# A change to a kernel

A Trainium2 kernel in raw Bass. Each change is traced through the code before it is run; then its result is given, and at the end why.

## The inputs

From the reference program:

~~~python
D_MODEL = 1024
BATCH = 1
SEQ = 512
DEPTH = 1
DEC_BATCH = 8
DEC_SEQ = 1
PAST_LEN = 1024
PAGE_SIZE = 128
D_RNN = D_MODEL
LRU_BLOCKS = 16
LRU_BW = D_RNN // LRU_BLOCKS
CONV_W = 4
LRU_C = 8.0
N_HEADS = 8
HEAD_DIM = 64
N_KV = 2
GROUP = N_HEADS // N_KV
D_Q = N_HEADS * HEAD_DIM
D_KV = N_KV * HEAD_DIM
ROPE_DIM = HEAD_DIM // 4
ROPE_THETA = 500000.0
CMP_LEN = 32
CMP_STRIDE = 16
CMP_HID = 256
SLC_BLOCK = 64
N_SEL = 16
WINDOW = 512
Q_BLOCK = 64
N_EXPERTS = 32
TOP_K = 4
D_FF = D_MODEL
SWIGLU_LIMIT = 7.0
SWIGLU_ALPHA = 1.702
EPS = 1e-6
NEG = -1e30
BIG = 1e30
kernel_name = 'hawk_nsa_moe_step'
~~~

The reference program's inputs, by name, type and shape:

~~~text
x_prompt: float32 [1, 512, 1024]
x_sample: float32 [8, 1, 1024]
page_table: int32 [8, 8]
cache_k_cmp: float32 [1, 80, 128, 2, 64]
cache_v_cmp: float32 [1, 80, 128, 2, 64]
cache_k_slc: float32 [1, 80, 128, 2, 64]
cache_v_slc: float32 [1, 80, 128, 2, 64]
cache_k_win: float32 [1, 8, 512, 2, 64]
cache_v_win: float32 [1, 8, 512, 2, 64]
state_h: float32 [1, 8, 1024]
state_conv: float32 [1, 8, 3, 1024]
g_mix: float32 [1, 1024]
w_in: float32 [1, 1024, 5400]
conv_w: float32 [1, 4, 1024]
conv_b: float32 [1, 1024]
lru_wa: float32 [1, 16, 64, 64]
lru_ba: float32 [1, 16, 64]
lru_wx: float32 [1, 16, 64, 64]
lru_bx: float32 [1, 16, 64]
lru_lambda: float32 [1, 1024]
g_q: float32 [1, 64]
g_k_cmp: float32 [1, 64]
g_k_slc: float32 [1, 64]
g_k_win: float32 [1, 64]
cmp_pos_k: float32 [1, 32, 64]
cmp_w1_k: float32 [1, 32, 64, 256]
cmp_w2_k: float32 [1, 256, 64]
cmp_pos_v: float32 [1, 32, 64]
cmp_w1_v: float32 [1, 32, 64, 256]
cmp_w2_v: float32 [1, 256, 64]
w_proj_a: float32 [1, 1024, 1024]
w_proj_b: float32 [1, 512, 1024]
w_out: float32 [1, 1024, 1024]
g_ffn: float32 [1, 1024]
router_w: float32 [1, 1024, 32]
router_b: float32 [1, 32]
exp_w_up: float32 [1, 32, 1024, 2048]
exp_b_up: float32 [1, 32, 2048]
exp_w_down: float32 [1, 32, 1024, 1024]
exp_b_down: float32 [1, 32, 1024]
~~~

## The kernel

This version passes the check below. Parts that the changes do not touch are left out, as marked.

~~~python
from contextlib import ExitStack
import itertools
import math
import numpy as np
import concourse.bass as bass
from concourse import mybir
ALU = mybir.AluOpType
ACT = mybir.ActivationFunctionType
AX = mybir.AxisListType.X
F32 = mybir.dt.float32
I32 = mybir.dt.int32
U32 = mybir.dt.uint32
F32R = mybir.dt.float32r
P = 128
D = 1024
KD = D // P
NPR = 512
NSA = 8
NT = NPR + NSA
# ... lines 20 to 29 left out
NG = 4
# ... lines 31 to 35 left out
TC = QC + KVC + 3 * NH
# ... lines 37 to 44 left out
NE = 32
TOPK = 4
RT = 5
RN = P
# ... lines 49 to 52 left out
EPS = 1e-6
LIMIT = 7.0
# ... lines 55 to 61 stand in the diff
        self.eng, self.own, self.n, self.last = eng, own, {}, None
    def __call__(self, ins, sem=None):
        sem = self.own if sem is None else sem
# ... lines 65 to 67 left out
    def settle(self):
        self.eng.wait_ge(*self.last)
# ... lines 70 to 72 left out
def build(nc, d):
    ctx = ExitStack()
    with ctx:
# ... lines 76 to 87 left out
        slab, slab_r = both("slab", KD * TC)
# ... lines 89 to 93 left out
        qT_st, qT_r = both("qT", NG * NT)
        qT = qT_st[:, :].rearrange("p (g t) -> p g t", g=NG)
        kT_st, kT_r = both("kT", 3 * NT)
        kT = kT_st[:, :].rearrange("p (b t) -> p b t", b=3)
        oT_st, oT_r = both("oT", NG * NT)
        oT = oT_st[:, :].rearrange("p (g t) -> p g t", g=NG)
        ident = sb("ident", [P, P])
        SMALL = 1670
        small = sb("small", [P, SMALL])
        bank = ctx.enter_context(nc.psum_tensor("bank", [P, 8, 512], F32))
# ... lines 104 to 115 left out
        onesm = part(P)
# ... lines 117 to 129 left out
        lt = part(4 * KD).rearrange("p (x m) -> p x m", x=4)
        ssq = part(TT * NHN).rearrange("p (t h) -> p t h", t=TT)
        rsq = part(TT * NHN).rearrange("p (t h) -> p t h", t=TT)
        eps1 = part(1)
        stat = part(32)
        cbias = part(4)
        ovf = part(2)
# ... lines 137 to 211 left out
        PT = qf[:, 0:1024].rearrange("p (h k) -> p h k", h=2)
        OA = qf[:, 1024:1536].rearrange("p (g v e) -> p g v e", g=NG, v=NKV)
# ... lines 214 to 220 stand in the diff
        MH = [ring_r[:, 5 * SLOT + m * NT:5 * SLOT + (m + 1) * NT] for m in range(KD - 1)] + [wide_r[:, 2040:2040 + NT]]
# ... lines 222 to 234 stand in the diff
        rwt = qtf[:, 0:KD * NE].rearrange("p (k e) -> p k e", k=KD)
        rcon = qtf[:, 256:256 + 4 * NE + 128 + 8]
        rbias, iota_e, tri, gcol = rcon[:, 0:32], rcon[:, 32:64], rcon[:, 64:64 + RN], rcon[:, 64 + RN:64 + RN + KD]
        tokid = rcon[:, 200:200 + RT].bitcast(I32)
        m4 = qtf[:, 520:520 + RT * NE].rearrange("p (t e) -> p t e", t=RT)
        mx8 = qtf[:, 680:680 + RT * 8].rearrange("p (t k) -> p t k", t=RT)
        ix8 = qtf[:, 720:720 + RT * 8].rearrange("p (t k) -> p t k", t=RT)
        ixf = qtf[:, 760:760 + RT * 4].rearrange("p (t k) -> p t k", t=RT)
        gate = qtf[:, 780:780 + RT * 4].rearrange("p (t k) -> p t k", t=RT)
# ... lines 244 to 251 stand in the diff
        XHf, HHf = [slab_r[:, (2 + b) * D:(3 + b) * D].bitcast(F32) for b in (0, 2)]
        YR = [slab[:, (6 + b) * D:(7 + b) * D] for b in (0, 1)]
# ... lines 254 to 260 stand in the diff
        WH = [xn_r[:, 0:HALF], xn_r[:, HALF:2 * HALF], wide_r[:, 0:HALF], wide_r[:, HALF:2 * HALF],
              wide_r[:, 2 * HALF:3 * HALF], qT_r[:, 0:HALF]]
        WHf = [w.bitcast(F32) for w in WH]
        bias_raw = oT_st[:, 0:2 * D]
        bias_r = oT_r[:, 0:2 * D]
        trow = nc.dram_tensor("token_rows", (NT + P, D), F32).ap()
        table = nc.dram_tensor("slot_table", (NE * SLOTS, 2), I32).ap()
        S = {n: sem(n) for n in """
# ... lines 269 to 273 left out
            k_pages_in k_pages_in_pool v_pages_in v_pages_in_pool w2_in
            xs_hi xs_lo xp_hi xp_lo cs_done p1_copied gh_raw xp_ready vt_done cp_done pp_copied ghp_raw gh_gelu hrep_ready ck_done ck_copied ck_act
# ... lines 276 to 284 stand in the diff
        x_rows_in, t_out = ([sem(f"{n}{b}") for b in (0, 1)] for n in ("x_rows_in", "t_out"))
        y0_out = [sem(f"y0_out{b}") for b in range(3)]
# ... lines 287 to 303 left out
        def halves(pair, n=HN):
# ... lines 305 to 318 left out
        before = {}
# ... lines 320 to 337 left out
                return S["gate_done"], 2 * (j - 2 * KD) + 2
            return S["pa_done"], 2 * (j - 4 * KD) + 2
# ... lines 340 to 345 stand in the diff
        def page_numbers(eng, first):
            return [eng.value_load(pagetab[0:1, j:j + 1].bitcast(I32), min_val=0, max_val=d["n_phys"] - 1)
                    for j in range(first, first + HALF_PAGES)]
        @block.sync
        def _(sp):
# ... lines 351 to 420 left out
            sp.wait_ge(S["ovf_ready"], 1)
# ... lines 422 to 429 left out
        def _(pe):
            mm = pe.matmul
# ... lines 432 to 437 left out
            two_halves(3, onesm, xsq[:, 0, :], True, True).then_inc(S["x_summed"], 1)
# ... lines 439 to 461 left out
            for n, t in enumerate(TILES):
# ... lines 463 to 483 left out
                if n == 0:
                    pe.wait_ge(S["raw_used"], KD)
                    pe.sem_inc(S["tok_done"], 1)
# ... lines 487 to 681 left out
            def sample_compressed():
                pe.wait_ge(S["smp_dve"], 1)
                mm(bank[R, 1, :], qbd[:, :], ckT[:, :], start=True, stop=True).then_inc(S["smp_pe"], 1)
# ... lines 685 to 703 left out
            mm(bank[R, 1, 0:64], rmat[R, :], pgs[R, :], start=True, stop=True).then_inc(S["smp_pe"], 1)
# ... lines 705 to 792 left out
            pe.transpose(bank[0:HD, 0, 0:NROW], oS[R, :], ident[R, R]).then_inc(S["smp_pe"], 1)
# ... lines 794 to 807 left out
            def out_part(t, h, j):
# ... lines 809 to 811 left out
                elif j == 0:
                    pe.wait_ge(S["xm_ready"], 2 * t + h - 1)
# ... lines 814 to 818 left out
                if j == 1:
                    r.then_inc(S["wo_done"], 1)
            def turn_part(t, h):
                n = tile_rows(t)[1]
                pe.wait_ge(S["xm_ready"], 2 * t + h + 1)
                if t >= 1:
                    pe.wait_ge(S["t_copied"], 2 * t + h - 1)
# ... lines 826 to 828 left out
                r.then_inc(S["t_turned"], 1)
            def logits(t):
                n = tile_rows(t)[1]
                pe.wait_ge(S["t_copied"], 2 * t + 2)
                if 1 <= t < RT - 1:
                    pe.wait_ge(S["gd_copied"], t)
                out = bank[0:n, 0, 0:NE] if t == RT - 1 else bank[0:n, 4, t * NE:(t + 1) * NE]
# ... lines 836 to 867 stand in the diff
            out_part(0, 0, 1)
            out_part(0, 1, 0)
# ... lines 870 to 872 left out
            for t in range(1, RT):
                out_part(t, 0, 0)
                turn_part(t - 1, 1)
                if t >= 2:
                    down_bias(t - 2, 0)
                out_part(t, 0, 1)
                if t == 1:
                    pe.wait_ge(S["router_in"], ROUTER_IN)
                logits(t - 1)
# ... lines 882 to 899 stand in the diff
                    r = pe.transpose(bank[:, 6 + k // 4, (k % 4) * P:(k % 4 + 1) * P], GX[par][:, k * P:(k + 1) * P], ident[:, :])
                r.then_inc(S["x_turned"], 1)
            def turn_hidden(n, hf):
                pe.wait_ge(S["h_ready"], 2 * n + hf + 1)
                for f in range(4):
                    r = pe.transpose(bank[:, 6 + hf, f * P:(f + 1) * P], UU[hf][:, f * P:(f + 1) * P], ident[:, :])
                r.then_inc(S["h_turned"], 1)
            def up_chunk(n, c):
                pe.wait_ge(S["up_read"], 4 * n + c + 1)
                if c == 0:
                    pe.wait_ge(S["pick_set"], n + 1)
# ... lines 911 to 924 left out
            def down_half(n, c, h):
# ... lines 926 to 929 left out
                for f in range(2):
                    k = 4 * (c - 4) + 2 * h + f
                    for y in range(2):
                        cols = slice(y * 512, (y + 1) * 512)
                        for x, (a, w) in enumerate(((HH, wh), (HH, wl), (HL, wh))):
# ... lines 935 to 945 stand in the diff
                down_half(n, 4, 0)
                turn_hidden(n, 1)
                down_half(n, 4, 1)
                pe.wait_ge(S["hh_ready"], 2 * n + 2)
                pe.wait_ge(S["hl_ready"], 2 * n + 2)
                if following:
# ... lines 952 to 962 stand in the diff
            block_of(NE - 1, 1, False)
            pe.wait_ge(S["ovf_ready"], 1)
            most = pe.value_load(ovf[0:1, 1:2].bitcast(I32), min_val=0, max_val=NT)
            with pe.If(most > P):
                with pe.Fori(0, NE) as e:
# ... lines 968 to 971 left out
        def _(act):
# ... lines 973 to 975 left out
            for k in range(KD):
                if k % 2 == 0:
                    act.wait_ge(x_in[k // 2], 16)
                fn(xsq[:, k, :], xn[:, k, :], ACT.Square).then_inc(S["x_squared"], 1)
            act.wait_ge(S["x_summed"], 1)
            act.wait_ge(S["lam_ready"], 1)
            fn(split(rstd), halves(3), ACT.Sqrt, scale=1.0 / D, bias=eps1[:, 0:1]).then_inc(S["x_root"], 1)
            fn(lt[:, 1, :], lt[:, 0, :], ACT.Exp, scale=-1.0).then_inc(S["lam_exp"], 1)
# ... lines 984 to 999 left out
            for n, t in enumerate(TILES):
# ... lines 1001 to 1016 left out
                fn(rsq[0:m, t, :], ssq[0:m, t, :], ACT.Sqrt, scale=1.0 / HD, bias=eps1[0:m, 0:1]).then_inc(S["rs_root"], 1)
# ... lines 1018 to 1021 left out
            def gates_of(m):
# ... lines 1023 to 1026 left out
                fn(split(A[:, j, :]), halves(2), ACT.Tanh, scale=0.5, bias=hb[:, 0, m:m + 1]).then_inc(S["th_ready"], 1)
                act.wait_ge(S["i_done"], m + 1)
                fn(split(IX[:, j, :]), halves(3), ACT.Tanh, scale=0.5, bias=hb[:, 1, m:m + 1]).then_inc(S["ti_ready"], 1)
            def gate_tanh(j):
# ... lines 1031 to 1035 left out
                fn(out[:, h * HN:(h + 1) * HN], bank[:, 6 + h, 0:HN], ACT.Tanh, scale=0.5).then_inc(S["gate_out"], 1)
# ... lines 1037 to 1052 left out
            def roots(g):
                for j in range(4):
                    act.wait_ge(S["gap_ready"], 4 * g + j + 1)
                    fn(V[:, j, :], V[:, j, :], ACT.Sqrt, scale=0.25).then_inc(S["gap_root"], 1)
# ... lines 1057 to 1086 left out
            def exponentials(i):
# ... lines 1088 to 1096 left out
                for kv in range(NKV):
                    r = fn((PR if qt else PR0)[:, i % 2, kv, 0:n], bank[:, 2 * (i % 2) + kv, 0:n], ACT.Exp, scale=SCALE,
                           bias=stat[:, 4 * (i % 2) + kv:4 * (i % 2) + kv + 1],
                           accum_out=stat[:, 4 * (i % 2) + 2 + kv:4 * (i % 2) + 3 + kv])
# ... lines 1101 to 1153 left out
            def gelus(v):
                act.wait_ge(S["ghp_raw"], v + 1)
                act.wait_ge(S["gh_raw"], 4 * v + 4)
                for f in range(2):
                    bias = cbias[:, 2 * v + f:2 * v + f + 1]
                    fn(ghp[:, v, f, :], ghp[:, v, f, :], ACT.Gelu_apprx_tanh, bias=bias)
                    x = gh[:, v, f, :, :]
                    fn(x, x, ACT.Gelu_apprx_tanh, bias=bias).then_inc(S["gh_gelu"], 1)
            def compressed_exp(i):
                act.wait_ge(S["att_ce"], i + 1)
                fn(PRc[:, i, :], PRc[:, i, :], ACT.Exp, scale=SCALE).then_inc(S["att_cs"], 1)
# ... lines 1165 to 1189 left out
            fn(swc[R, :], swc[R, :], ACT.Exp, scale=SCALE, bias=stat[R, 8:9], accum_out=stat[R, 9:10]).then_inc(S["smp_act"], 1)
# ... lines 1191 to 1195 left out
            for j in range(2):
                act.wait_ge(S["att_pa"], NFULL + 1 + j)
                fn(kT[:, j, 0:512], bank[:, 6 + j, :], ACT.Copy).then_inc(S["att_ta"], 1)
            for b, src in ((0, sw[R, :]), (1, sww[R, 1:WIN])):
# ... lines 1200 to 1202 left out
                fn(src, src, ACT.Exp, scale=SCALE, bias=stat[R, o:o + 1], accum_out=stat[R, o + 1:o + 2]).then_inc(S["smp_act"], 1)
# ... lines 1204 to 1222 left out
            def turned_gates(t):
                n = tile_rows(t)[1]
                act.wait_ge(S["gd_turned"], t + 1)
                if t >= 1:
                    act.wait_ge(S["bd_done"], 2 * t)
                fn(gdT[0:NE, 0:n], bank[0:NE, 4, 256:256 + n], ACT.Copy).then_inc(S["gd_copied"], 1)
            def turned_part(t, h):
                n = tile_rows(t)[1]
                act.wait_ge(S["t_turned"], 2 * t + h + 1)
                if t >= 1:
                    act.wait_ge(S["lg_done"], t)
                fn(tT[:, 4 * h:4 * h + 4, 0:n], bank[:, 2 + h, :].rearrange("p (k t) -> p k t", k=4)[:, :, 0:n], ACT.Copy)\
                    .then_inc(S["t_copied"], 1)
# ... lines 1236 to 1249 stand in the diff
                x = ixf[0:n, t, :]
                fn(x, x, ACT.Exp, bias=stat[0:n, 2:3], accum_out=stat[0:n, 3:4]).then_inc(S["ex_done"], 1)
            def high_half(n, c, h):
                if h == 0:
                    act.wait_ge(ring_in[eslot[c]], 16 * n + 16 + ebase[c])
                act.wait_ge(S["half_used"], 12 * n + 2 * c + h + 7)
                fn(WH[(2 * c + h) % 6], ring[:, half_of(c, h)], ACT.Copy).then_inc(S["wh_ready"], 1)
            for t in range(RT):
                if t >= 1:
                    turned_part(t - 1, 1)
# ... lines 1260 to 1275 stand in the diff
                if t == 2:
# ... lines 1277 to 1288 stand in the diff
                fn(XH, bank[:, 6:8, :].rearrange("p b (k t) -> p (b k) t", k=4), ACT.Copy).then_inc(S["xh_ready"], 1)
            def gated(n, hf):
# ... lines 1291 to 1299 left out
            def block_of(n, par, following, gated_by_dve=True):
                high_half(n, 2, 1)
                high_half(n, 3, 0)
                gated(n, 0)
                high_half(n, 3, 1)
                high_half(n, 4, 0)
                high_half(n, 4, 1)
                turned_hidden(n, 0)
                high_half(n, 5, 0)
                gated(n, 1)
                high_half(n, 5, 1)
                if following:
                    high_half(n + 1, 0, 0)
                turned_hidden(n, 1)
                if following:
                    high_half(n + 1, 0, 1)
                    turned_rows(n + 1)
                    high_half(n + 1, 1, 0)
                    high_half(n + 1, 1, 1)
                    high_half(n + 1, 2, 0)
                act.wait_ge(S["rows_free"], n + 1)
                if gated_by_dve:
                    act.wait_ge(S["gate_set"], n + 1)
                act.wait_ge(S["half_used"], 12 * n + 24)
# ... lines 1324 to 1336 stand in the diff
            block_of(NE - 1, 1, False)
            act.wait_ge(S["ovf_ready"], 1)
            most = act.value_load(ovf[0:1, 1:2].bitcast(I32), min_val=0, max_val=NT)
            with act.If(most > P):
                with act.Fori(0, NE) as e:
# ... lines 1342 to 1346 left out
        def _(dve):
            v = nc.vector
            mine = Steps(dve, S["dve_steps"])
            def one(ins, sem=None):
                mine(ins, sem)
                mine.settle()
# ... lines 1353 to 1740 left out
            dve.sem_inc(S["hrep_ready"], 1)
# ... lines 1742 to 1788 left out
            v.tensor_copy(bias_r[2 * NE:P, :], ident[2 * NE:P, 0:1].to_broadcast([P - 2 * NE, 2 * D])).then_inc(S["bias_ready"], 1)
            dve.wait_ge(S["router_in"], ROUTER_IN)
            one(v.tensor_tensor(rwt, rwt, gcol.rearrange("p (k o) -> p k o", o=1).to_broadcast([P, KD, NE]), ALU.mult))
            def residual(t, h):
                n = tile_rows(t)[1]
                dve.wait_ge(S["wo_done"], 2 * t + h + 1)
                if h == 0:
                    dve.wait_ge(x_rows_in[t % 2], 16 * (t // 2 + 1))
                if t >= 3:
                    dve.wait_ge(y0_out[t % 3], 16)
                x = xm[0:n, t % 3, columns(h)]
# ... lines 1800 to 1813 stand in the diff
                dve.wait_ge(S["lg_done"], t + 1)
# ... lines 1815 to 1827 stand in the diff
                dve.wait_ge(S["ex_done"], t + 1)
                one(v.reciprocal(stat[N, 5:6], stat[N, 3:4]))
                one(v.tensor_scalar(gate[N, t, :], ixf[N, t, :], stat[N, 5:6], None, ALU.mult))
                if t >= 2:
                    dve.wait_ge(S["gd_turned"], t - 1)
                g = gd[t % 2][N, :]
                one(v.tensor_scalar(g, ohall[N, t, 0, :], gate[N, t, 0:1], None, ALU.mult))
# ... lines 1835 to 1845 stand in the diff
                mine(v.tensor_copy(pairs[N, t, :, 1], gate[N, t, :]))
                one(v.tensor_reduce(dst[N, t, :], x, AX, ALU.add))
                one(v.tensor_copy(dsti[N, t, :].bitcast(I32), dst[N, t, :]), S["ent_ready"])
            def first_rows(t, h):
# ... lines 1850 to 1899 stand in the diff
                                XHf.rearrange("p (k t) -> p k t", k=KD), ALU.subtract).then_inc(S["xl_ready"], 1)
            def gate_column(e, par):
                v.tensor_copy(entf[par][:, 1:2], entall[:, bass.ds(e, 1), 1:2].rearrange("p e x -> p (e x)")).then_inc(S["gate_set"], 1)
            def pick_expert(e):
                v.tensor_copy(pick_r, pick[:, bass.ds(e, 1)].to_broadcast([P, P])).then_inc(S["pick_set"], 1)
            def gate_part(n, hf):
                dve.wait_ge(S["half_used"], 12 * n + 4 * hf + 14)
                v.tensor_scalar(AA, bank[:, 2 * hf, :], LIMIT, None, ALU.min).then_inc(S["up_read"], 1)
            def hidden_part(n, hf):
                dve.wait_ge(S["half_used"], 12 * n + 4 * hf + 16)
                v.tensor_scalar(UU[hf], bank[:, 2 * hf + 1, :], LIMIT, -LIMIT, ALU.min, ALU.max).then_inc(S["up_read"], 1)
# ... lines 1911 to 1917 left out
            def lead(n, e):
                pick_expert(e)
                low_rows(n)
                for c in (0, 1):
# ... lines 1922 to 1931 stand in the diff
                hidden_part(n, 0)
# ... lines 1933 to 1938 stand in the diff
                hidden_part(n, 1)
# ... lines 1940 to 1957 stand in the diff
            block_of(NE - 2, NE - 2, True, 0)
            block_of(NE - 1, NE - 1, False, 1)
            dve.wait_ge(S["ovf_ready"], 1)
            most = dve.value_load(ovf[0:1, 1:2].bitcast(I32), min_val=0, max_val=NT)
# ... lines 1962 to 1967 left out
        def _(pool):
            dma = pool.dma_start
            dma(ident[:, :], d["ident"]).then_inc(S["ident_in"], 16)
            dma(pagetab[0:1, :].bitcast(I32), d["pages"]).then_inc(S["page_in"], 16)
            dma(gain.rearrange("p h c -> p (h c)"), d["gains"]).then_inc(S["gains_in"], 16)
            pool.wait_ge(S["qk_ready"], TT)
            dma(oT_st[:, 0:2 * KD * P], d["blockw"]).then_inc(S["bd_in"], 16)
            for t in range(TT):
                m = fraction(t)
                dma(d["o_kv"][t * P:t * P + m, :], kvraw[0:m, t, 0:KVC]).then_inc(S["kv_out"], 16)
            dma(d["o_vwin"][:, WIN - 1, :], kvraw[0:NSA, QT_N, VC + 2 * P:VC + 3 * P]).then_inc(S["kv_out"], 16)
            dma(table, d["table0"]).then_inc(S["table_in"], 16)
            dma(trow[NT:NT + P, :], d["zeros"]).then_inc(S["table_in"], 16)
            dma(d["y"][NT:NT + P, :], d["zeros"]).then_inc(S["table_in"], 16)
            pool.wait_ge(S["page_in"], 16)
            numbers = page_numbers(pool, HALF_PAGES)
            def second_pages(name, src, signal):
                for other in dict.fromkeys(before[name]):
                    pool.wait_ge(*frees[other])
                for i, number in enumerate(numbers, HALF_PAGES):
                    dma(chunk(name, 2)[:, i * P:(i + 1) * P], src[bass.ds(number * P, P), :]).then_inc(signal, 16)
            second_pages("xsk", d["k_cmp"], S["k_pages_in_pool"])
            dma(d["o_kwin"][:, :, 0:WIN - 1], d["k_win"][:, :, 1:WIN]).then_inc(S["outs_done"], 16)
            dma(d["o_vwin"][:, 0:WIN - 1, :], d["v_win"][:, 1:WIN, :]).then_inc(S["outs_done"], 16)
            pool.wait_ge(S["qk_dve"], TT)
            dma(d["o_kwin"][:, :, WIN - 1], kT[:, 2, NPR:NT], allow_slow_non_contiguous=True).then_inc(S["outs_done"], 16)
            pool.wait_ge(S["y_ready"], KD)
            dma(d["o_h"], hout).then_inc(S["outs_done"], 16)
            dma(d["o_pconv"], pconv).then_inc(S["outs_done"], 16)
            dma(d["o_sconv"], xps).then_inc(S["outs_done"], 16)
            pool.wait_ge(S["kv_out"], 16 * (TT + 1))
            dma(kvraw[:, 0:2, 0:384], d["w2"].rearrange("p (v c) -> p v c", v=2)).then_inc(S["w2_in"], 16)
# ... lines 2000 to 2003 left out
            dma(gffn[:, :], d["g_ffn"]).then_inc(S["router_in"], 16)
            dma(bdn[:, :], d["b_down"]).then_inc(S["router_in"], 16)
# ... lines 2006 to 2011 stand in the diff
                dma(d["y"][a:a + n, :], xm[0:n, t % 3, :]).then_inc(y0_out[t % 3], 16)
            def rows_in(t):
                a, n = tile_rows(t)
                dma(xr[0:n, t % 2, :], d["x_rows"][a:a + n, :]).then_inc(x_rows_in[t % 2], 16)
# ... lines 2016 to 2019 left out
            for x in (0, 1):
                dma(bias_raw[x * NE:(x + 1) * NE, :], d["b_up"]).then_inc(S["bup_in"], 16)
            pool.wait_ge(S["table_in"], 48)
            def scatter(t):
                n = tile_rows(t)[1]
                pool.wait_ge(S["ent_ready"], t + 1)
                for k in range(TOPK):
                    pool.indirect_dma_start(out=table, out_offset=bass.IndirectOffsetOnAxis(ap=dsti[0:n, t, k:k + 1].bitcast(U32), axis=0),
                                            in_=pairs[0:n, t, k, :].bitcast(I32), in_offset=None)\
                        .then_inc(S["scattered"], 16)
            for t in range(RT):
                if t >= 1:
                    scatter(t - 1)
                if 2 <= t < RT - 1:
                    first_rows_out(t - 2)
                pool.wait_ge(S["t_ready"], t + 1)
                a, n = tile_rows(t)
                dma(trow[a:a + n, :], tn[0:n, t % 2, :]).then_inc(t_out[t % 2], 16)
                if t + 2 < RT:
# ... lines 2039 to 2050 stand in the diff
                    .then_inc(S["xg_in"], 16)
            def add_rows(n, par, index):
# ... lines 2053 to 2055 left out
                pool.sem_inc(S["rows_free"], 1)
                pool.indirect_dma_start(out=d["y"][:, :], out_offset=bass.IndirectOffsetOnAxis(ap=index, axis=0),
# ... lines 2058 to 2069 stand in the diff
                        pool.wait_ge(S["x_turned"], e)
                    gather(e + 1, (e + 1) % 2, rows_of(e + 1))
                if e >= 1:
                    add_rows(e - 1, (e - 1) % 2, rows_of(e - 1))
            add_rows(NE - 1, 1, rows_of(NE - 1))
            pool.wait_ge(S["y_added"], 16 * NE)
            pool.wait_ge(S["ovf_ready"], 1)
            most = pool.value_load(ovf[0:1, 1:2].bitcast(I32), min_val=0, max_val=NT)
            slots_of = table.rearrange("(s e) x -> s e x", e=NE)
            with pool.If(most > P):
                with pool.Fori(0, NE) as e:
                    for b in range(4):
                        n, par = 4 * e + (NE + b), b % 2
                        dma(ent[par][:, :], slots_of[(b + 1) * P:(b + 2) * P, bass.ds(e, 1), :].rearrange("s o x -> s (o x)"))\
                            .then_inc(S["ent_in"], 16)
                        pool.wait_ge(S["ent_in"], 64 * e + (16 * b + 32))
                        pool.sem_inc(S["pool_steps"], 1)
# ... lines 2087 to 2090 left out
def _constants():
# ... lines 2092 to 2113 left out
    half, pair, head = np.arange(16) // 8, np.arange(16) % 8 // 2, np.arange(16) % 2
# ... lines 2115 to 2117 left out
    c["selh"] = pad(np.arange(8)[None, :] == (rg * 2 + rv)[:, None])
    c["selv"] = pad(np.arange(2)[None, :] == rv[:, None])
    c["rmat"] = pad((rn * 2 + rv)[:, None] == (rn * 2 + rv)[None, :])
    c["emat"] = pad(np.arange(NSA)[:, None] == rn[None, :])
    c["iota16"] = np.tile(np.arange(16, dtype=f), (P, 1))
# ... lines 2123 to 2128 stand in the diff
def _layouts(x):
    c = _constants()
# ... lines 2131 to 2190 left out
    d["g_ffn"] = np.broadcast_to(x["g_ffn"][0], (P, D))
    d["b_down"] = x["exp_b_down"][0]
    d["router_w"] = flat(x["router_w"][0].reshape(KD, P, NE).transpose(1, 0, 2))
# ... lines 2194 to 2199 stand in the diff
    up = x["exp_w_up"][0].reshape(NE, KD, P, 4, 512).transpose(0, 3, 2, 1, 4)[:, [0, 2, 1, 3]]
    down = x["exp_w_down"][0].reshape(NE, 2, 4, P, D).transpose(0, 1, 3, 2, 4)
    d["w_exp"] = np.concatenate([up.reshape(NE, 4, P, SLOT), down.reshape(NE, 2, P, SLOT)], 1).reshape(NE * 6 * P, SLOT)
    return {n: np.ascontiguousarray(a) for n, a in d.items()}, phys
_OUTPUTS = {"y": (NT + P, D), "o_kv": (NT, KVC), "o_kwin": (P, NSA, WIN), "o_vwin": (NSA, WIN, P),
# ... lines 2205 to 2229 left out
~~~

## The check

Each version is built for the chip and then run in the instruction-level simulator with its race detector on. The run must end, and the outputs must be finite and agree with the reference within bounds. A version can fail by a data race, a semaphore race, a deadlock, NaN or inf, wrong values, a read of memory that it has not written, or a refusal by the build. The simulator fills memory that was never written with NaN and refuses most reads of bytes that still belong to an earlier tile.

## Change 1, to the kernel above

~~~diff
--- before.py
+++ after.py
@@ -55,7 +55,7 @@
 ALPHA = 1.702
 SLOT = 4096
 NSLOT = 6
-ROUTER_IN = 80
+ROUTER_IN = 96
 VC = 3 * NKV * HD
 class Steps:
     def __init__(self, eng, own):
@@ -214,7 +214,9 @@
         mT = slab[:, 0:KD * NT].rearrange("p (k t) -> p k t", k=KD)
         SGB = [mT[:, m, :] for m in range(KD)]
         SGA = [ring[:, 5 * SLOT + m * NT:5 * SLOT + (m + 1) * NT] for m in range(KD - 1)] + [qf[:, 2040:2040 + NT]]
-        sq_rows = kT[:, :, :].rearrange("p b t -> p (b t)")[:, 0:D]
+        sq_rows = kT_st[:, 0:D]
+        slot_iota = kT_st[:, 1040:1040 + P]
+        first_oh = [kT_st[:, 1168 + b * P:1168 + (b + 1) * P] for b in range(2)]
         WOH = [ring_r[:, (2 + h) * SLOT:(3 + h) * SLOT] for h in range(2)]
         WOHf = [x.bitcast(F32) for x in WOH]
         WOL = [ring_r[:, slot_of[f"wo{h}"] * SLOT:(slot_of[f"wo{h}"] + 1) * SLOT] for h in range(2)]
@@ -222,13 +224,13 @@
         MHf = [x.bitcast(F32) for x in MH]
         ML = [slab_r[:, m * NT:(m + 1) * NT] for m in range(KD)]
         xm = slab[:, 5184:5184 + 3 * D].rearrange("p (b n) -> p b n", b=3)
-        tn = slab[:, 8288:8288 + 2048].rearrange("p (b n) -> p b n", b=2)
+        tn = slab[:, 8256:8256 + 2048].rearrange("p (b n) -> p b n", b=2)
         kvf = kvraw[:, :, :].rearrange("p t c -> p (t c)")
         tT = kvf[:, 0:KD * P].rearrange("p (k t) -> p k t", k=KD)
         xr = kvf[:, 1024:1024 + 2048].rearrange("p (b n) -> p b n", b=2)
-        lg = kvf[:, 3072:3072 + RT * NE].rearrange("p (t e) -> p t e", t=RT)
-        gd = [kvf[:, 3360:3360 + NE], kvf[:, 3520:3520 + NE]]
-        gdT = kvf[:, 3392:3392 + P]
+        lg = qT_st[:, 1720:1720 + RT * NE].rearrange("p (t e) -> p t e", t=RT)
+        gd = [qT_st[:, 1880:1880 + NE], qT_st[:, 1912:1912 + NE]]
+        gdT = qT_st[:, 1944:1944 + P]
         gffn = qf[:, 0:D]
         bdn = slab[0:NE, 4160:4160 + D]
         qtf = qT_st
@@ -244,8 +246,8 @@
         rs = qtf[:, 800:832]
         posn = qtf[:, 832:832 + RT * NE].rearrange("p (t e) -> p t e", t=RT)
         dst = qtf[:, 992:992 + RT * 4].rearrange("p (t k) -> p t k", t=RT)
-        dsti = qtf[:, 1012:1012 + RT * 4].rearrange("p (t k) -> p t k", t=RT)
-        pairs = qtf[:, 1032:1032 + RT * 8].rearrange("p (t k x) -> p t k x", t=RT, k=4)
+        dsti = kT_st[:, 1424:1424 + RT * 4].rearrange("p (t k) -> p t k", t=RT)
+        pairs = kT_st[:, 1444:1444 + RT * 8].rearrange("p (t k x) -> p t k x", t=RT, k=4)
         ohall = qtf[:, 1080:1080 + RT * 4 * NE].rearrange("p (t k e) -> p t k e", t=RT, k=4)
         GX = [slab[:, b * D:(b + 1) * D] for b in (0, 1)]
         XH, XL, HH, HL = [slab_r[:, (2 + b) * D:(3 + b) * D].rearrange("p (k t) -> p k t", k=KD) for b in range(4)]
@@ -254,7 +256,7 @@
         AA = slab[:, 8192:8704]
         SG = slab[:, 8704:9216]
         UU = [slab[:, 9216 + b * 512:9728 + b * 512] for b in (0, 1)]
-        pick_r = slab_r[:, 10240:10368]
+        pick_r = slab_r[:, 10304:10432]
         pick = causal[:, 0:NE]
         entall = causal[:, NE:3 * NE].rearrange("p (e x) -> p e x", x=2)
         HALF = SLOT // 2
@@ -276,9 +278,9 @@
             att_s att_max att_p att_pc att_ce att_cs att_ta att_pa att_pv att_o vwin_in
             smp_pe smp_dve smp_act smp_max
             gate_done gate_out pa_done pb_done m_ready
-            wo_done router_in xm_ready ss2 rstd2 t_ready t_turned t_copied lg_done ex_in ex_done gd_ready gd_turned
+            wo_done router_in xm_ready row_norm t_ready x_picked oh_ready t_turned t_copied lg_done ex_in ex_done gd_ready gd_turned
             gd_copied bd_done y0_ready m4_ready pos_done ent_ready table_in scattered bup_in ovf_ready
-            bias_hi bias_ready pick_ready pick_set
+            bias_hi bias_ready pick_set
             xg_in ent_in gate_set rows_free x_turned xh_ready xl_ready half_used up_read sig_ready h_ready h_turned hh_ready hl_ready
             wh_ready wl_ready y_scaled y_added
             outs_done""".split()}
@@ -340,6 +342,8 @@
         chunk_free = [frees[x] for x in ("pb", "wo0", "wo0", "wo1", "wo1", "wo1")]
         def tile_rows(t):
             return (NPR, NSA) if t == 0 else ((t - 1) * P, P)
+        def bias_bank(t, h):
+            return 4 if (t, h) == (RT - 1, 1) else 5
         def columns(h):
             return slice(h * 512, (h + 1) * 512)
         HALF_PAGES = NPAGES // 2
@@ -836,32 +840,49 @@
                 for k in range(KD):
                     r = mm(out, tT[:, k, 0:n], rwt[:, k, :], start=k == 0, stop=k == KD - 1)
                 r.then_inc(S["lg_done"], 1)
+            def place_out(t):
+                n = tile_rows(t)[1]
+                return bank[0:n, 1, 0:NE] if t == RT - 1 else bank[0:n, 4, 160:160 + NE]
+            def places_before(t):
+                n = tile_rows(t)[1]
+                pe.wait_ge(S["m4_ready"], t if t == RT - 1 else t + 1)
+                for u in range(t):
+                    o = tile_rows(u)[1]
+                    mm(place_out(t), onesm[0:o, 0:n], m4[0:o, u, :], start=u == 0, stop=False)
             def places(t):
                 n = tile_rows(t)[1]
                 pe.wait_ge(S["m4_ready"], t + 1)
-                if t == RT - 1:
-                    pe.wait_ge(S["gd_copied"], t)
-                for u in range(t + 1):
+                mm(place_out(t), tri[0:n, 0:n], m4[0:n, t, :], start=t == 0, stop=True).then_inc(S["pos_done"], 1)
+            def totals():
+                pe.wait_ge(S["gd_copied"], RT - 1)
+                for u in range(RT):
                     o = tile_rows(u)[1]
-                    lhs = tri if u == t else onesm
-                    r = mm(bank[0:n, 4, 160:160 + NE], lhs[0:o, 0:n], m4[0:o, u, :], start=u == 0, stop=u == t)
+                    r = mm(bank[:, 4, 192:192 + NE], onesm[0:o, :], m4[0:o, u, :], start=u == 0, stop=u == RT - 1)
                 r.then_inc(S["pos_done"], 1)
-                if t == RT - 1:
-                    for u in range(RT):
-                        o = tile_rows(u)[1]
-                        r = mm(bank[:, 1, 0:NE], onesm[0:o, :], m4[0:o, u, :], start=u == 0, stop=u == RT - 1)
-                    r.then_inc(S["pos_done"], 1)
+            def first_expert(t):
+                n = tile_rows(t)[1]
+                pe.wait_ge(S["t_ready"], t + 1)
+                pe.wait_ge(S["oh_ready"], t + 1)
+                if t == 0:
+                    for b in range(2):
+                        mm(bank[:, 6 + b, :], first_oh[1][0:n, :], gffn[0:n, 0:512], start=True, stop=False)
+                for k in range(KD):
+                    r = mm(bank[:, 6 + k // 4, (k % 4) * P:(k % 4 + 1) * P], tn[0:n, t % 2, k * P:(k + 1) * P],
+                           first_oh[t % 2][0:n, :], start=False, stop=t == RT - 1 and k % 4 == 3)
+                r.then_inc(S["x_turned" if t == RT - 1 else "x_picked"], 1)
             def turn_gates(t):
                 n = tile_rows(t)[1]
                 pe.wait_ge(S["gd_ready"], t + 1)
                 pe.wait_ge(S["ent_ready"], t + 1)
+                if t == RT - 1:
+                    pe.wait_ge(S["ovf_ready"], 1)
                 pe.transpose(bank[0:NE, 4, 256:256 + n], gd[t % 2][0:n, :], ident[0:n, 0:n]).then_inc(S["gd_turned"], 1)
             def down_bias(t, h):
                 n = tile_rows(t)[1]
                 pe.wait_ge(S["gd_copied"], t + 1)
                 if t + h >= 1:
-                    pe.wait_ge(S["y0_ready"], 2 * t + h)
-                mm(bank[0:n, 5, :], gdT[0:NE, 0:n], bdn[:, columns(h)], start=True, stop=True).then_inc(S["bd_done"], 1)
+                    pe.wait_ge(S["y0_ready"], 2 * t if t == RT - 1 else 2 * t + h)
+                mm(bank[0:n, bias_bank(t, h), :], gdT[0:NE, 0:n], bdn[:, columns(h)], start=True, stop=True).then_inc(S["bd_done"], 1)
             pe.wait_ge(S["m_ready"], 2 * KD + 6)
             pe.sem_inc(S["half_used"], 12)
             out_part(0, 0, 0)
@@ -882,18 +903,21 @@
                 out_part(t, 1, 0)
                 if t >= 2:
                     down_bias(t - 2, 1)
+                places_before(t - 1)
                 places(t - 1)
                 out_part(t, 1, 1)
                 turn_part(t, 0)
                 turn_gates(t - 1)
+                if t < RT - 1:
+                    first_expert(t - 1)
             turn_part(RT - 1, 1)
+            places_before(RT - 1)
+            down_bias(RT - 2, 0)
             logits(RT - 1)
+            first_expert(RT - 2)
             places(RT - 1)
-            down_bias(RT - 2, 0)
-            down_bias(RT - 2, 1)
-            turn_gates(RT - 1)
-            down_bias(RT - 1, 0)
-            down_bias(RT - 1, 1)
+            first_expert(RT - 1)
+            totals()
             def turn_rows(n, par):
                 pe.wait_ge(S["xg_in"], 16 * n + 16)
                 for k in range(KD):
@@ -935,11 +959,18 @@
                             r = mm(bank[:, 4 + y, :], a[:, k, :], w[:, f, cols],
                                    start=k == 0 and x == 0, stop=k == KD - 1 and x == 2)
                 r.then_inc(S["half_used"], 1)
-            def block_of(n, par, following):
+            def block_of(n, par, following, last_biases=False):
                 for c in range(3):
                     up_chunk(n, c)
+                    if last_biases and c == 0:
+                        down_bias(RT - 2, 1)
+                        turn_gates(RT - 1)
+                    if last_biases and c == 1:
+                        down_bias(RT - 1, 0)
+                        down_bias(RT - 1, 1)
                 turn_hidden(n, 0)
                 up_chunk(n, 3)
+                pe.wait_ge(S["y0_ready"], 2 * RT)
                 pe.wait_ge(S["y_scaled"], n + 1)
                 pe.wait_ge(S["hh_ready"], 2 * n + 1)
                 pe.wait_ge(S["hl_ready"], 2 * n + 1)
@@ -952,11 +983,10 @@
                     turn_rows(n + 1, 1 - par)
                 down_half(n, 5, 0)
                 down_half(n, 5, 1)
-            pe.wait_ge(S["xm_ready"], 2 * RT)
-            pe.wait_ge(S["y0_ready"], 2 * RT)
             pe.wait_ge(S["bias_ready"], 3)
-            turn_rows(0, 0)
-            with pe.Fori(0, NE // 2 - 1) as pair:
+            block_of(0, 0, True, True)
+            block_of(1, 1, True)
+            with pe.Fori(1, NE // 2 - 1) as pair:
                 block_of(2 * pair, 0, True)
                 block_of(2 * pair + 1, 1, True)
             block_of(NE - 2, 0, True)
@@ -1236,14 +1266,14 @@
             def row_squares(t, h):
                 n = tile_rows(t)[1]
                 act.wait_ge(S["xm_ready"], 2 * t + h + 1)
-                fn(sq_rows[0:n, columns(h)], xm[0:n, t % 3, columns(h)], ACT.Square, accum_out=stat[0:n, 26 + h:27 + h]).then_inc(S["ss2"], 1)
+                fn(sq_rows[0:n, columns(h)], xm[0:n, t % 3, columns(h)], ACT.Square, accum_out=stat[0:n, 26 + h:27 + h]).then_inc(S["row_norm"], 1)
                 if h == 0:
-                    act.wait_ge(S["ss2"], 3 * t + 1)
-                    fn(stat[0:n, 0:1], stat[0:n, 26:27], ACT.Identity, scale=1.0 / D, bias=eps1[0:n, 0:1]).then_inc(S["ss2"], 1)
+                    act.wait_ge(S["row_norm"], 4 * t + 1)
+                    fn(stat[0:n, 0:1], stat[0:n, 26:27], ACT.Identity, scale=1.0 / D, bias=eps1[0:n, 0:1]).then_inc(S["row_norm"], 1)
             def row_root(t):
                 n = tile_rows(t)[1]
-                act.wait_ge(S["ss2"], 3 * t + 3)
-                fn(stat[0:n, 1:2], stat[0:n, 27:28], ACT.Sqrt, scale=1.0 / D, bias=stat[0:n, 0:1]).then_inc(S["rstd2"], 1)
+                act.wait_ge(S["row_norm"], 4 * t + 3)
+                fn(stat[0:n, 1:2], stat[0:n, 27:28], ACT.Sqrt, scale=1.0 / D, bias=stat[0:n, 0:1]).then_inc(S["row_norm"], 1)
             def chosen(t):
                 n = tile_rows(t)[1]
                 act.wait_ge(S["ex_in"], t + 1)
@@ -1260,16 +1290,17 @@
                 row_squares(t, 0)
                 if t >= 1:
                     chosen(t - 1)
+                turned_part(t, 0)
                 if t == RT - 1:
                     fn(lt[:, 0, 0:1], eps1[:, 0:1], ACT.Sqrt)
-                turned_part(t, 0)
+                    turned_gates(t - 1)
                 row_squares(t, 1)
                 if t == RT - 1:
                     turned_part(t, 1)
                 row_root(t)
-                if t >= 1:
+                if 1 <= t < RT - 1:
                     turned_gates(t - 1)
-                if t == 1:
+                if t == 0:
                     act.wait_ge(S["bup_in"], 32)
                     fn(bias_r[0:NE, :], bias_raw[0:NE, :], ACT.Copy).then_inc(S["bias_ready"], 1)
                     fn(WH[0][NE:2 * NE, :], bias_raw[NE:2 * NE, :], ACT.Copy).then_inc(S["bias_hi"], 1)
@@ -1277,12 +1308,11 @@
                     act.wait_ge(S["bias_ready"], 3)
                 if t in (2, 3):
                     high_half(0, 0, t - 2)
-            fn(lt[:, 0, 0:1], eps1[:, 0:1], ACT.Exp)
-            chosen(RT - 1)
             act.wait_ge(S["t_ready"], RT)
             act.wait_ge(S["wo_done"], 2 * RT)
             high_half(0, 1, 0)
-            turned_gates(RT - 1)
+            fn(lt[:, 0, 0:1], eps1[:, 0:1], ACT.Exp)
+            chosen(RT - 1)
             act.sem_inc(S["y_scaled"], 1)
             def turned_rows(n):
                 act.wait_ge(S["x_turned"], n + 1)
@@ -1324,13 +1354,14 @@
                 fn(YR[par].rearrange("p (b n) -> p b n", b=2), bank[:, 4:6, :], ACT.Copy, scale=entf[par][:, 1:2])\
                     .then_inc(S["y_scaled"], 1)
             act.wait_ge(S["lg_done"], RT)
+            turned_rows(0)
             high_half(0, 1, 1)
+            turned_gates(RT - 1)
+            high_half(0, 2, 0)
             act.wait_ge(S["bd_done"], 2 * RT)
-            act.wait_ge(S["y0_ready"], 2 * RT)
-            turned_rows(0)
-            act.wait_ge(S["scattered"], 16 * RT * TOPK)
-            high_half(0, 2, 0)
-            with act.Fori(0, NE // 2 - 1) as pair:
+            block_of(0, 0, True)
+            block_of(1, 1, True)
+            with act.Fori(1, NE // 2 - 1) as pair:
                 block_of(2 * pair, 0, True)
                 block_of(2 * pair + 1, 1, True)
             block_of(NE - 2, 0, True)
@@ -1800,14 +1831,19 @@
                 one(v.scalar_tensor_tensor(x, bank[0:n, h, :], 0.5, xr[0:n, t % 2, columns(h)], ALU.mult, ALU.add), S["xm_ready"])
             def row_scale(t):
                 n = tile_rows(t)[1]
-                dve.wait_ge(S["rstd2"], t + 1)
+                dve.wait_ge(S["row_norm"], 4 * t + 4)
                 one(v.reciprocal(stat[0:n, 4:5], stat[0:n, 1:2]))
             def normalise(t):
                 n = tile_rows(t)[1]
                 if t >= 2:
                     dve.wait_ge(t_out[t % 2], 16 * (t // 2))
+                    dve.wait_ge(S["x_picked"], t - 1)
                 one(v.scalar_tensor_tensor(tn[0:n, t % 2, :], xm[0:n, t % 3, :], stat[0:n, 4:5], gffn[0:n, :], ALU.mult, ALU.mult),
                     S["t_ready"])
+            def to_weigh(t):
+                N = slice(0, tile_rows(t)[1])
+                mine(v.tensor_scalar(stat[N, 2:3], mx8[N, t, 0:1], -1.0, None, ALU.mult))
+                one(v.tensor_copy(ixf[N, t, :], mx8[N, t, 0:4]), S["ex_in"])
             def choose(t):
                 n = tile_rows(t)[1]
                 N = slice(0, n)
@@ -1815,13 +1851,12 @@
                 out = bank[N, 0, 0:NE] if t == RT - 1 else bank[N, 4, t * NE:(t + 1) * NE]
                 one(v.scalar_tensor_tensor(lg[N, t, :], out, stat[N, 4:5], rbias[N, :], ALU.mult, ALU.add))
                 one(v.max(mx8[N, t, :], lg[N, t, :]))
-                mine(v.tensor_scalar(stat[N, 2:3], mx8[N, t, 0:1], -1.0, None, ALU.mult))
-                one(v.tensor_copy(ixf[N, t, :], mx8[N, t, 0:4]), S["ex_in"])
+                if t < RT - 1:
+                    to_weigh(t)
                 one(v.max_index(ix8[N, t, :].bitcast(U32), mx8[N, t, :], lg[N, t, :]))
                 one(v.tensor_copy(rs[N, 0:4], ix8[N, t, 0:4].bitcast(U32)))
-                for k in range(TOPK):
-                    mine(v.tensor_scalar(ohall[N, t, k, :], iota_e[N, :], rs[N, k:k + 1], None, ALU.is_equal))
-                mine.settle()
+                one(v.tensor_tensor(ohall[N, t, :, :], iota_e[N, :].rearrange("p (o e) -> p o e", o=1).to_broadcast([n, 4, NE]),
+                                    rs[N, 0:4].rearrange("p (k o) -> p k o", o=1).to_broadcast([n, 4, NE]), ALU.is_equal))
                 one(v.tensor_reduce(m4[N, t, :], ohall[N, t, :, :].rearrange("p k e -> p e k"), AX, ALU.add), S["m4_ready"])
             def weigh(t):
                 N = slice(0, tile_rows(t)[1])
@@ -1835,11 +1870,19 @@
                 for k in range(1, TOPK):
                     one(v.scalar_tensor_tensor(g, ohall[N, t, k, :], gate[N, t, k:k + 1], g, ALU.mult, ALU.add),
                         S["gd_ready"] if k == TOPK - 1 else None)
+            def positions(t):
+                n = tile_rows(t)[1]
+                N = slice(0, n)
+                dve.wait_ge(S["pos_done"], t + 1)
+                out = bank[N, 1, 0:NE] if t == RT - 1 else bank[N, 4, 160:160 + NE]
+                one(v.scalar_tensor_tensor(posn[N, t, :], out, float(NE), iota_e[N, :], ALU.mult, ALU.add))
+                if t >= 2:
+                    dve.wait_ge(S["x_picked"], t - 1)
+                one(v.tensor_scalar(first_oh[t % 2][N, :], slot_iota[N, :], posn[N, t, 0:1], m4[N, t, 0:1], ALU.is_equal, ALU.mult),
+                    S["oh_ready"])
             def places(t):
                 n = tile_rows(t)[1]
                 N = slice(0, n)
-                dve.wait_ge(S["pos_done"], t + 1)
-                one(v.scalar_tensor_tensor(posn[N, t, :], bank[N, 4, 160:160 + NE], float(NE), iota_e[N, :], ALU.mult, ALU.add))
                 x = ohall[N, t, :, :]
                 one(v.tensor_tensor(x, x, posn[N, t, :].rearrange("p (o e) -> p o e", o=1).to_broadcast([n, 4, NE]), ALU.mult))
                 mine(v.tensor_copy(pairs[N, t, :, 0].bitcast(I32), tokid[N, t:t + 1].to_broadcast([n, 4])))
@@ -1850,50 +1893,37 @@
                 n = tile_rows(t)[1]
                 dve.wait_ge(S["bd_done"], 2 * t + h + 1)
                 x = xm[0:n, t % 3, columns(h)]
-                one(v.tensor_tensor(x, x, bank[0:n, 5, :], ALU.add), S["y0_ready"])
+                one(v.tensor_tensor(x, x, bank[0:n, bias_bank(t, h), :], ALU.add), S["y0_ready"])
             def low_half(n, c, h):
                 dve.wait_ge(S["wh_ready"], 12 * n + 2 * c + h + 1)
                 v.tensor_tensor(ring_r[:, half_of(c, h)], ring[:, half_of(c, h)], WHf[(2 * c + h) % 6], ALU.subtract)\
                     .then_inc(S["wl_ready"], 1)
+            one(v.tensor_tensor(pick, ident[:, 0:NE], ident[:, NE:2 * NE], ALU.add))
+            one(v.memset(first_oh[1], 0.0))
             for t in range(RT):
                 residual(t, 0)
+                if t >= 2:
+                    first_rows(t - 2, 0)
                 if t >= 1:
                     choose(t - 1)
                     weigh(t - 1)
-                if t >= 2:
-                    first_rows(t - 2, 0)
-                if t >= 1:
+                    positions(t - 1)
                     places(t - 1)
                 residual(t, 1)
-                if t == RT - 1:
-                    row_scale(t)
-                    choose(t)
-                    normalise(t)
                 if t >= 2:
                     first_rows(t - 2, 1)
-                if t < RT - 1:
-                    row_scale(t)
-                    normalise(t)
-                if t == 2:
+                row_scale(t)
+                normalise(t)
+                if t == 0:
                     dve.wait_ge(S["bias_hi"], 1)
                     v.tensor_tensor(bias_r[NE:2 * NE, :], bias_raw[NE:2 * NE, :], WHf[0][NE:2 * NE, :], ALU.subtract)\
                         .then_inc(S["bias_ready"], 1)
                 if t in (2, 3):
                     low_half(0, 0, t - 2)
-            weigh(RT - 1)
-            places(RT - 1)
-            dve.wait_ge(S["pos_done"], RT + 1)
-            one(v.tensor_reduce(ovf[:, 0:1], bank[:, 1, 0:NE], AX, ALU.max))
-            one(v.tensor_copy(ovf[:, 1:2].bitcast(I32), ovf[:, 0:1]), S["ovf_ready"])
-            first_rows(RT - 2, 0)
-            first_rows(RT - 2, 1)
-            low_half(0, 1, 0)
-            first_rows(RT - 1, 0)
-            first_rows(RT - 1, 1)
-            low_half(0, 1, 1)
-            v.tensor_tensor(pick, ident[:, 0:NE], ident[:, NE:2 * NE], ALU.add).then_inc(S["pick_ready"], 1)
+            choose(RT - 1)
+            positions(RT - 1)
+            to_weigh(RT - 1)
             dve.sem_inc(S["up_read"], 4)
-            dve.wait_ge(S["pick_ready"], 1)
             def low_rows(n):
                 dve.wait_ge(S["xh_ready"], n + 1)
                 v.tensor_tensor(XL, bank[:, 6:8, :].rearrange("p b (k t) -> p (b k) t", k=4),
@@ -1922,10 +1952,10 @@
                     for h in (0, 1):
                         low_half(n, c, h)
             def block_of(n, e, following, par=None):
-                if par is not None:
-                    gate_column(e, par)
                 low_half(n, 2, 0)
                 low_half(n, 2, 1)
+                dve.wait_ge(t_out[0], 48)
+                dve.wait_ge(t_out[1], 32)
                 gate_part(n, 0)
                 low_half(n, 3, 0)
                 low_half(n, 3, 1)
@@ -1933,6 +1963,8 @@
                 low_half(n, 4, 0)
                 low_half(n, 4, 1)
                 gate_part(n, 1)
+                dve.wait_ge(y0_out[0], 32)
+                dve.wait_ge(y0_out[2], 16)
                 low_hidden(n, 0)
                 low_half(n, 5, 0)
                 low_half(n, 5, 1)
@@ -1940,18 +1972,28 @@
                 if following:
                     pick_expert(e + 1)
                     low_half(n + 1, 0, 0)
+                if par is not None:
+                    dve.wait_ge(S["ent_in"], 16)
+                    gate_column(e, par)
                 low_hidden(n, 1)
                 if following:
                     low_half(n + 1, 0, 1)
                     low_rows(n + 1)
                     low_half(n + 1, 1, 0)
                     low_half(n + 1, 1, 1)
-            dve.wait_ge(t_out[1], 32)
             pick_expert(0)
+            weigh(RT - 1)
+            places(RT - 1)
             low_rows(0)
-            dve.wait_ge(y0_out[0], 32)
-            dve.wait_ge(y0_out[2], 16)
-            dve.wait_ge(S["ent_in"], 16)
+            dve.wait_ge(S["pos_done"], RT + 1)
+            one(v.tensor_reduce(ovf[:, 0:1], bank[:, 4, 192:192 + NE], AX, ALU.max))
+            one(v.tensor_copy(ovf[:, 1:2].bitcast(I32), ovf[:, 0:1]), S["ovf_ready"])
+            first_rows(RT - 2, 0)
+            low_half(0, 1, 0)
+            first_rows(RT - 2, 1)
+            low_half(0, 1, 1)
+            first_rows(RT - 1, 0)
+            first_rows(RT - 1, 1)
             with dve.Fori(0, NE // 2 - 1) as pair:
                 block_of(2 * pair, 2 * pair, True, 0)
                 block_of(2 * pair + 1, 2 * pair + 1, True, 1)
@@ -2006,6 +2048,7 @@
             dma(rwt.rearrange("p k e -> p (k e)"), d["router_w"]).then_inc(S["router_in"], 16)
             dma(rcon[:, 0:2 * NE + RN + KD], d["rcon"]).then_inc(S["router_in"], 16)
             dma(tokid, d["tokid"]).then_inc(S["router_in"], 16)
+            dma(slot_iota, d["slot_iota"]).then_inc(S["router_in"], 16)
             def first_rows_out(t):
                 a, n = tile_rows(t)
                 pool.wait_ge(S["y0_ready"], 2 * t + 2)
@@ -2039,12 +2082,13 @@
                     rows_in(t + 2)
             first_rows_out(RT - 3)
             scatter(RT - 1)
+            first_rows_out(RT - 2)
             pool.wait_ge(S["scattered"], 16 * RT * TOPK)
             for b in (0, 1):
                 pool.wait_ge(t_out[b], 16 * ((RT + 1 - b) // 2))
             dma(entall, table[0:P * NE, :].rearrange("(s e) x -> s e x", e=NE).bitcast(F32)).then_inc(S["ent_in"], 16)
+            first_rows_out(RT - 1)
             pool.wait_ge(S["ent_in"], 16)
-            pool.sem_inc(S["rows_free"], 1)
             def gather(n, par, index):
                 pool.indirect_dma_start(out=GX[par][:, :], out_offset=None, in_=trow[:, :],
                                         in_offset=bass.IndirectOffsetOnAxis(ap=index, axis=0))\
@@ -2058,12 +2102,12 @@
                                         in_=YR[par], in_offset=None, compute_op=ALU.add).then_inc(S["y_added"], 16)
             def rows_of(e):
                 return entall[:, e, 0:1].bitcast(U32)
-            gather(0, 0, rows_of(0))
-            first_rows_out(RT - 2)
-            first_rows_out(RT - 1)
+            gather(1, 1, rows_of(1))
+            pool.sem_inc(S["xg_in"], 16)
             for b in range(3):
                 pool.wait_ge(y0_out[b], 16 * ((RT + 2 - b) // 3))
-            for e in range(NE):
+            pool.sem_inc(S["rows_free"], 1)
+            for e in range(1, NE):
                 if e + 1 < NE:
                     pool.wait_ge(S["xg_in"], 16 * e + 16)
                     if e >= 1:
@@ -2123,6 +2167,7 @@
     c["rcon"] = np.concatenate([np.tile(np.arange(NE, dtype=f), (P, 1)),
                                 (np.arange(P)[:, None] < np.arange(RN)[None, :]).astype(f)], 1)
     c["tokid"] = ((np.arange(RT)[None, :] + QT_N) % RT * P + np.arange(P)[:, None]).astype(np.int32)
+    c["slot_iota"] = np.tile(NE * np.arange(P, dtype=f), (P, 1))
     slots = np.arange(NE * SLOTS)
     c["table0"] = np.stack([TRASH + slots // NE % P, 0 * slots], 1).astype(np.int32)
     return c
@@ -2194,6 +2239,7 @@
     d["rbias"] = np.broadcast_to(x["router_b"][0], (P, NE))
     d["rcon"] = np.concatenate([d.pop("rbias"), c["rcon"], chan(x["g_ffn"][0])], 1)
     d["tokid"] = c["tokid"]
+    d["slot_iota"] = c["slot_iota"]
     d["table0"] = c["table0"]
     d["zeros"] = np.zeros((P, D), f)
     d["b_up"] = x["exp_b_up"][0]
~~~

### Trace

**Step 1. The diff in order.**
- ROUTER_IN goes from 80 to 96, for one more DMA (`slot_iota`).
- `sq_rows` is now kT_st 0:1024, `slot_iota` 1040:1168, `first_oh` 1168:1424, `dsti` 1424:1444, `pairs` 1444:1484.
- `tn` moves to slab 8256:10304 and `pick_r` to 10304:10432. `lg`, `gd` and `gdT` move to qT_st 1720:2072.
- `ss2` and `rstd2` merge into `row_norm`. `x_picked` and `oh_ready` are new, and `pick_ready` goes.
- PE: `place_out`, `places_before`, `totals` (bank 4, 192:224) and `first_expert` (banks 6 and 7) are added. The last biases go inside block 0, and `turn_rows(0)` goes.
- ACT: the `scattered` and `y0_ready` waits go, and blocks 0 and 1 are peeled.
- DVE: `positions` and `to_weigh` are added. The `t_out`, `y0_out` and `ent_in` waits move into `block_of`.
- Pool: no gather for expert 0, `xg_in` is bumped by hand, and `rows_free` comes later.
- Host: the `slot_iota` data is added.

**Step 2. Sizes.** The kT width is 3*520 = 1560, so 1484 fits. The o_kwin store reads kT from 1552 and touches no new name. The qT width is 2080; `ohall` ends at 1080+640 = 1720, where `lg` begins, and `gdT` ends at 2072. TC is taken as 512+768+24 = 1304, so the slab is 10432 wide, exactly the end of `pick_r`. The pool waits before the router loads are among the lines left out, so the order of the `slot_iota` load against the last kT readers is not judged.

**Step 3. Is `row_norm` counted right?** Each t adds square, identity, square and root, four in all. For t=0 the waits are 1, 3 and 4; for t=4 they are 17, 19 and 20. Each equals the increments that must precede it.

**Step 4. `first_expert` in PSUM.** At t=0 `mm(bank[:, 6 + b, :], first_oh[1][0:n, :], gffn[0:n, 0:512], start=True, stop=False)` multiplies the memset zeros, so both banks hold zeros with their bits set. Later products use start=False and add, as the Trainium skill's PSUM page states for a set bit. `posn[...,0]` is 32*position, `slot_iota` is 32*slot, and m4 masks unchosen tokens. Empty slots become zero, as the zero trash rows gave before. The values agree.

**Step 5. Reuse of the two `first_oh` and `tn` halves.** `normalise(2)` waits x_picked 1 and `positions(3)` waits 2, while `positions(4)` waits 3. `first_expert(2)` runs in PE trip t=3, before any of the later waits needs it. No cycle forms.

**Step 6. Bank 4 and bank 1.** `totals` waits gd_copied 4 and follows `first_expert(4)`, whose oh_ready 5 means DVE has finished its position read. `turn_gates(4)` waits `ovf_ready`, so the reduction of 192:224 is over. `down_bias(4,1)` uses bank 4 after gd_copied 5. The last place group in bank 1 starts after `turn_part(4,1)` waited xm_ready 10, hence after `residual(4,1)` read bank 1. `up_chunk` gets its banks only after `dve.sem_inc(S["up_read"], 4)`, behind `choose(4)` and `positions(4)`.

**Step 7. Can the peeled block lock up?** PE does `up_chunk(0,0)`, then `down_bias(3,1)` on y0_ready 7. DVE supplies 7 through `first_rows(3,0)`, after ovf_ready; its bd_done 7 came from `down_bias(3,0)` before the block. `turn_gates(4)` then needs ent_ready 5, given before `low_rows(0)`. ACT does `high_half(0,1,1)`, `turned_gates(4)`, `high_half(0,2,0)` and then waits bd_done 10, which PE reaches after `up_chunk(0,1)`. `low_half(0,1,1)` follows `first_rows(3,1)` on bd_done 8, and `down_bias(4,1)` waits only y0_ready 8. The sequence advances.

**Step 8. WH[5] = qT_r[:, 0:2048] over the router data.** Its first ACT write, `high_half(0,2,1)`, follows bd_done 10. That needs gd_copied 5, then `turn_gates(4)`, then ent_ready 5 and ovf_ready. DVE's uses are finished and PE's reads of `gdT` are complete. `dsti` and `pairs`, still read by scatters, now sit in kT, which explains the removed `scattered` wait.

**Step 9. xg_in.** `gather(1)` gives 16 and `pool.sem_inc(S["xg_in"], 16)` gives 16. The first wait is 32 on both Pool and PE, so both contributions are needed. x_turned is 1 from `first_expert(4)` and 2 from `turn_rows(1)`, matching `turned_rows`.

**Step 10. Slab reuse on entering DVE's first block.** The output stores read `xm[0:n, t % 3, :]`: xm[0] is 5184:6208, xm[1] is 6208:7232, xm[2] is 7232:8256. HL is 5120:6144 and overlaps xm[0]. YR is 6144:8192, and ACT writes it only after `rows_free`, which now follows all the `y0_out` waits. HH 4096:5120 overlaps `bdn` at 4160, covered for ACT by bd_done 10.

**Step 11. AA.** `AA = slab[:, 8192:8704]` covers 8192:8256, the last 64 columns of xm[2], and 448 columns of tn[0]. `gate_part(n, 0)` writes it. Before it now stand `dve.wait_ge(t_out[0], 48)` and `dve.wait_ge(t_out[1], 32)`, which cover tn. `dve.wait_ge(y0_out[2], 16)` stands only after `gate_part(n, 1)`. Formerly it stood before the loop. Does anything else order the y store of tile 2 before AA's write?

**Step 12. Following that question.** Pool issues `first_rows_out(RT-3)`, tile 2, after the loop, so after the trow store of t=4. Reaching t_out[0] 48 therefore says nothing about it, and the Trainium skill's DMA page says two DMAs are not ordered by queue, only by the completion semaphore. `residual` waits y0_out only for t=3 and t=4, on [0] and [1]. `gate_part(0,0)` waits half_used 14, from `up_chunk(0,0)`; PE's visible waits there are on DVE and ACT. ACT reaches `rows_free` only at the end of block 0. DVE's `ent_in` wait comes after both gate parts. No printed chain reaches y0_out[2]. The y0_ready count covers DVE's add into xm, which starts the DMA, not its read.

**Step 13. The other moved waits.** y0_out[0] 32 stands before `low_hidden(0,0)`, the first DVE write of HL, which is early enough. SG and UU lie in tn, covered by the `t_out` waits. `gate_column` after ent_in 16 is ordered. Only AA's 64 columns escape.

**Step 14. Weighing.** The uncovered pair is the DMA read of slab 8192:8256 on 128 partitions for tile 2, and VectorE's write by `v.tensor_scalar(AA, ...)` in trip 0. In time the store probably finishes long before, so values would likely be right, but nothing orders the two. The detector should report a data race. No deadlock or wrong value was found ahead of it. The remaining doubt is the left-out SP and PE lines and a detector that might judge by actual overlap.

Verdict before the run: it fails with a data race (chance of passing: 17 in 100).

### Result

The version failed with a data race.

~~~text
RaceCondition: Single-core race (core 0)
WRITE(slab) without proper synchronization with prior op READ(slab) that updates y0_out2 to 16, but this WRITE only waited on y0_out2 >= 0. The prior op is SDMA packets on SWDGE queue 0 (qPoolDynamic) engines 0,1,2,3,4,5,6,7,8,9,10,11,12,13,14,15 (#184 on engine 0).
Prior Instruction I-13136 :  PL DMACopy wait:S[y0_ready]>=6 out=[dt.float32@out_y_set+131072:[[1024, 128], [1, 1024]]] in=[dt.float32@slab_set+7232:[[10432, 128], [1, 1024]]] queue=qPoolDynamic mode=Copy oob_is_err=True cce_op=AluOpType.bypass single_packet=False ant_dge_precooked=False  update:S[y0_out2]+=16
Current Instruction I-11691 : DVE TensorScalarPtr wait:S[half_used]>=R[DVE_tmp_11688] out=[dt.float32@slab_set+8192:[[10432, 128], [1, 512]]] in=[dt.float32@bank_set:[[4096, 128], [1, 512]], 7] op0=AluOpType.min reverse0=False op1=AluOpType.bypass reverse1=False apply_transpose=False is_tensor_scalar_addr=False is_scalar_tensor_tensor=False is_tensor_tensor_scan=False negate_second_output=False  update:S[up_read]++1
~~~

## Trying a fix

Steps 11 and 12 found it: I-13136 is the `y` store of tile 2, reading slab from 7232, and I-11691 is the `AA` write at 8192 in `gate_part(n, 0)`. The wait for `y0_out[2]` at 16 must precede that write.

~~~diff
--- before.py
+++ after.py
@@ -1957,4 +1957,5 @@
                 dve.wait_ge(t_out[0], 48)
                 dve.wait_ge(t_out[1], 32)
+                dve.wait_ge(y0_out[2], 16)
                 gate_part(n, 0)
                 low_half(n, 3, 0)
@@ -1965,5 +1966,4 @@
                 gate_part(n, 1)
                 dve.wait_ge(y0_out[0], 32)
-                dve.wait_ge(y0_out[2], 16)
                 low_hidden(n, 0)
                 low_half(n, 5, 0)
~~~

The store's full count now stands before the first write of `AA`. Pool issues that store on `y0_ready` 6, which `first_rows(2, 1)` gives before DVE's first block, so no cycle arises. No count or size changes. `HL` keeps `y0_out[0]` 32, and `YR` stays behind `rows_free`. What remains is a fault later in the expert loop or in left-out lines that this one hid, judged less likely than a pass. Chance of passing: 85 in 100.

The patched version stopped with an error in the simulator.

~~~text
RuntimeError: Attempt to update semaphore #212 xg_in but it's being used by a software dma
~~~

### A second try, on top of the first

The first fault is gone and one it hid now shows. The message no longer names slab or `y0_out2`. It names `xg_in`, which the change bumps with `pool.sem_inc(S["xg_in"], 16)` right after `gather(1, 1, rows_of(1))` has taken it as its completion semaphore; the simulator refuses that update. The 16 stands in for the dropped gather of expert 0: `turn_rows(1)` on PE and Pool's trip `e` = 1 both wait for 32. The repair must supply those 16 by a DMA. Lowering the printed waits would likely leave left-out overflow waits too high. A second load of `slot_iota` from Pool serves: it writes the same values, and its last reader, `positions(4)`, ended before `ent_ready` 5, for which `scatter(4)` waited. No other printed `sem_inc` touches a DMA semaphore.

~~~diff
--- before.py
+++ after.py
@@ -2104,5 +2104,5 @@
                 return entall[:, e, 0:1].bitcast(U32)
             gather(1, 1, rows_of(1))
-            pool.sem_inc(S["xg_in"], 16)
+            dma(slot_iota, d["slot_iota"]).then_inc(S["xg_in"], 16)
             for b in range(3):
                 pool.wait_ge(y0_out[b], 16 * ((RT + 2 - b) // 3))
~~~

Only DMAs on Pool's queue now raise `xg_in`, and every total stays as before. The first waits ask for 32, which needs both transfers in full, and `gather(2)` is issued only after Pool's own wait for 32. The load writes kT_st 1040:1168, clear of `dsti`, `pairs` and every `WH` half. The first load of those bytes is ordered through DVE's `router_in` wait. Another hidden fault in the expert loop is the chief risk. Chance of passing: 82 in 100.

The patched version passed the check.

The run confirms that both patches together clear the check, though the patched version was not run on a chip. They cure both faults. Given up are the overlap of the first `gate_part` with the store of tile 2 and a start without a second load into `slot_iota`. That lowered waits would leave overflow waits too high was a guess at left-out lines. The second try said that the repair must supply the 16 by a DMA; that is too strong, since lowering every wait on `xg_in` by 16, those in left-out lines included, would also match the counts. Its statement that only DMAs raise `xg_in` rests on the printed lines. No printed place calls for another mend.

## Why change 1 failed

Two rules decide. The Trainium skill's DMA page: only the full completion increment shows that a DMA is done. Before the change, `dve.wait_ge(y0_out[2], 16)` stood ahead of the loop and so ahead of every write of `AA`. The waits on t_out that now stand before `gate_part(n, 0)` cover `tn`, but not the `y` store of tile 2.

The same page has a semaphore dedicated to DMA. Before the change only gathers raised `xg_in` at the printed places; the change adds an engine's increment, and the simulator refuses one while a software DMA is using the semaphore. The total of 32 was right, but not the means of reaching it. What a chip would do with that increment was not run.

On a chip nothing holds the write back, so rows of y could be corrupted. The store probably ends much earlier in time; not run.

The trace in hindsight. The forecast was right about the first fault, by the real cause; steps 11 and 12 decided it. Step 9 counted `xg_in` correctly, but did not ask whether an engine may raise a semaphore that a DMA is using, and the second fault lay there. Step 2 left the kT readers before the `slot_iota` load to omitted lines, and step 12 relied on omitted SP and PE lines adding no order; the first result settles the latter, and the patched version's pass shows no fault at the former. Step 14's doubt whether the detector needs actual overlap in time is settled only in that it reported the missing order.

To carry over. When a wait on a DMA's completion semaphore is moved later, list by column range every buffer that overlaps the bytes the DMA reads or writes. Check that the first write to any byte it reads, and the first read or write of any byte it writes, even in the last few columns, is still ordered after its completion, by that wait or by another chain. When a DMA is dropped, do not make up its count with an engine's increment on a semaphore that other software DMAs still use.
